# A change to a kernel

A Trainium2 kernel in raw Bass. Each change is traced through the code before it is run; then its result is given, and at the end why.

## The inputs

From the reference program:

~~~python
D_MODEL = 1024
BATCH = 1
SEQ = 512
DEPTH = 1
D_MIX = D_MODEL
DIFF_WIDTH = D_MIX // 2
DIFF_HEADS = 4
DIFF_QK_DIM = 64
DIFF_V_DIM = DIFF_WIDTH // DIFF_HEADS
NSA_WIDTH = D_MIX - DIFF_WIDTH
NSA_HEADS = 8
NSA_HEAD_DIM = NSA_WIDTH // NSA_HEADS
NSA_KV_HEADS = 2
NSA_GROUP = NSA_HEADS // NSA_KV_HEADS
CMP_BLOCK = 32
CMP_STRIDE = 16
CMP_HIDDEN = 256
SEL_BLOCK = 64
SEL_TOPK = 8
N_LOCAL_BLOCKS = 2
FORCE_BONUS = 1000.0
WINDOW = 512
Q_BLOCK = 128
SEL_Q_BLOCK = 32
RMS_EPS = 1e-6
NEG_BIG = -1e30
COL_DIFF_Q = DIFF_HEADS * 2 * DIFF_QK_DIM
COL_DIFF_K = DIFF_HEADS * 2 * DIFF_QK_DIM
COL_DIFF_V = DIFF_WIDTH
COL_DIFF_Z = DIFF_WIDTH
COL_NSA_Q = NSA_WIDTH
COL_NSA_KV = 6 * NSA_KV_HEADS * NSA_HEAD_DIM
COL_NSA_Z = NSA_WIDTH
COL_NSA_GATE = 3 * NSA_HEADS
IN_COLS = COL_DIFF_Q + COL_DIFF_K + COL_DIFF_V + COL_DIFF_Z + COL_NSA_Q + COL_NSA_KV + COL_NSA_Z + COL_NSA_GATE
D_CONV = 512
CONV_K = 3
N_HEADS = 8
HEAD_DIM = 64
D_ATTN = N_HEADS * HEAD_DIM
N_IDX_HEADS = 8
def setup_inputs(seed=0):
    out = dict(first_inputs(seed))
    for name, value in second_inputs(seed + 1).items():
        if name != "x":
            out[name + "_2"] = value
    return out
def setup_inputs(seed=0):
    import zlib
    import numpy as np
    out = dict(_drawn_inputs(seed))
    spreads = {}
    factors = {'norm_g': 2.673,
     'diff_q_norm_g': 4.71,
     'diff_k_norm_g': 5.756,
     'diff_lambda_q1': 34.09,
     'diff_lambda_k2': 3.112,
     'diff_subln_g': 4.824,
     'nsa_q_norm_g': 8.0,
     'nsa_k_norm_g': 8.0,
     'cmp_pos': 3.667,
     'cmp_b1': 8.0,
     'g_mix_2': 2.696,
     'b_gate_2': 8.0,
     'g_ffn_2': 11.792,
     'g_final_2': 7.745,
     'rel_bias_2': 3.434}
    for name, (base, spread) in spreads.items():
        noise = np.random.default_rng([zlib.crc32(name.encode()), seed]).standard_normal(out[name].shape)
        drawn = base * np.exp(spread * noise) if base else spread * noise
        out[name] = __import__('jax').numpy.asarray(drawn.astype(out[name].dtype))
    for name, factor in factors.items():
        out[name] = (out[name] * factor).astype(out[name].dtype)
    return out
~~~

## The kernel

This version passes the check below. Parts that the changes do not touch are left out, as marked.

~~~python
import math
from contextlib import ExitStack
import concourse.bass as bass
import numpy as np
from concourse import mybir
P = 128
T = 512
D = 1024
NT = T // P
ND = D // P
DH = 64
DIFF_HEADS = 4
NSA_HEADS = 8
KVH = 2
GROUP = NSA_HEADS // KVH
CMP_BLOCK, CMP_STRIDE, CMP_HIDDEN = 32, 16, 256
NCMP = (T - CMP_BLOCK) // CMP_STRIDE + 1
NPAIR = CMP_BLOCK // 2
DSA_HEADS = 8
TOPK = min(256, T // 4)
BUCKETS, MAX_EXACT, MAX_DISTANCE = 32, 16, 128
DFF = 2816
NFF = DFF // P
EPS = 1e-6
LAM_INIT = 0.8 - 0.6 * math.exp(0.0)
BIG = 1e30
TAKEN = -3e38
BIASW = 640
C_DQ, C_DK, C_DV, C_DZ, C_NQ, C_KV, C_NZ, C_NG = 0, 512, 1024, 1536, 2048, 2560, 3328, 3840
C_CB, C_CC, C_CX, C_Q, C_K, C_V, C_IQ, C_IK, C_IW, C_GA, C_GB = (
    0, 512, 1024, 1536, 2048, 2112, 2176, 2688, 2752, 2760, 3784)
R_NORM, R_MIX, R_FFN, R_BGATE, R_CONV, R_B1, R_POS = 0, 8, 16, 24, 40, 52, 56
R_GDQ, R_GDK, R_GNQ, R_GKC, R_GKS, R_GKW = 88, 89, 90, 91, 92, 93
NROWS = 94
N_SMALL = 23
K_IDENT, K_ONES, K_MASK, K_CMASK, K_CVALID, K_END = 0, 128, 256, 768, 896, 1024
# ... lines 37 to 55 left out
    def __init__(self, name, parts, nk, width, tiles=None, k0=0, evac=None, first=True, last=True, raw=False,
                 aux=0, act=False):
        self.name, self.parts, self.nk, self.width = name, parts, nk, width
        self.tiles, self.k0, self.evac = tiles, k0, evac
        self.first, self.last, self.raw, self.aux, self.act = first, last, raw, aux, act
def build(nc, a, out):
    F32, F32R, F16 = mybir.dt.float32, mybir.dt.float32r, mybir.dt.float16
    ACT, ALU, AX = mybir.ActivationFunctionType, mybir.AluOpType, mybir.AxisListType
    def rows_of(w, r0, nk, c0, width):
        return w[r0 * P:(r0 + nk) * P, c0:c0 + width].rearrange("(k p) n -> p k n", p=P)
    steps = []
    def feature_units(name, w, c0, n, evac, aux=0, first_index=0):
        for j in range(n):
            steps.append(("unit", Unit(name, [(rows_of(w, 0, ND, c0 + 256 * j, 256), 0, 256)], ND, 256,
                                       tiles=[(0, P, evac, first_index + 2 * j), (P, P, evac, first_index + 2 * j + 1)],
                                       aux=aux)))
    def token_units(name, w, c0, evac, half, ktiles=ND, act=False):
        starts = list(range(0, ktiles, 4))
        for s in starts:
            nk = min(4, ktiles - s)
            steps.append(("unit", Unit(name, [(rows_of(w, s, nk, c0, 512), 0, 512)], nk, 512, k0=s,
                                       evac=(evac, half), first=s == 0, last=s == starts[-1], act=act)))
    w1in, w2in = a["w_in"][0], a["w_in_2"][0]
    def cmp_unit(kv, half):
        w1 = a["cmp_w1"][0, kv].rearrange("(q p) n -> p q n", p=P)
        steps.append(("unit", Unit("cmp_w1", [(w1[:, 8 * half:8 * half + 8, :], 0, CMP_HIDDEN)], 8, CMP_HIDDEN,
                                   k0=8 * half, evac=("hidden", kv), first=half == 0, last=half == 1, raw=True)))
# ... lines 83 to 128 left out
        for half in range(2):
# ... lines 130 to 136 left out
    FFN_STEPS = DFF // 256
# ... lines 138 to 142 left out
    plan = []
    released = []
    units = []
    for kind, body in steps:
        at = dict(unit=n_unit, split=n_split, tile=n_tile, part=n_part, aux=n_aux, h=n_h, act=n_act, res=n_res,
                  sc=n_sc, ve=n_ve)
# ... lines 149 to 213 left out
    with ctx:
        def sb(name, shape, dt=F32):
            return ctx.enter_context(nc.sbuf_tensor(name, shape, dt))
        def sem(name):
            return ctx.enter_context(nc.semaphore(name))
        LRING = 7
# ... lines 220 to 233 left out
        L = sb("L", [P, LRING, T])
        PT = sb("PT", [P, 3, T])
# ... lines 236 to 249 left out
        def region(start, *shape):
            n = int(np.prod(shape))
            v = pool[:, start:start + n]
            if len(shape) == 2:
                v = v.rearrange("p (a b) -> p a b", b=shape[1])
            if len(shape) == 3:
                v = v.rearrange("p (a b c) -> p a b c", b=shape[1], c=shape[2])
            return v
# ... lines 258 to 278 left out
        def gate(j):
            return pool[:, 8192 + T * j:8192 + T * j + T]
        split_sources = dict(nsa=[(nzt[:, m, :], 4 + m) for m in range(4)],
                             branches=[(ya[:, m, :], m) for m in range(4)] + [(ot2[:, m, :], 4 + m) for m in range(4)],
                             merged=[(gate(m), m) for m in range(ND)])
        act = region(0, NFF, T)
        gfin = region(NFF * T, D)
        def causal_window(i):
            return slice(T - P - P * i, T)
        def work_of(i):
            o = {1: 0, 2: 256, 3: 640}[i]
            return work[:, o:o + P * (i + 1)]
        def pm_of(i):
            o = P * (i * (i + 1) // 2)
            return pm[:, o:o + P * (i + 1)]
        bank = [ctx.enter_context(nc.psum_tensor(f"bank{j}", [P, T], F32)) for j in range(8)]
        S_BANKS, O_BANKS = [4, 5, 3], [7, 2]
        ST_MN, ST_SM, ST_R, ST_C = 0, 16, 64, 72
        ST_EPS, ST_NEGLAM, ST_SS, ST_RS, ST_RR, ST_LAM = 80, 81, 84, 64, 92, 96
        ST_CMN, ST_CSM, ST_TOP, ST_DSS = 100, 116, 132, 160
        ST_C2 = 192
        ST_DR = 32
# ... lines 301 to 304 left out
        raw_in = [sem("raw_in0"), sem("raw_in1")]
        hi_done, lo_done = sem("hi_done"), sem("lo_done")
        part_done, tile_done = sem("part_done"), sem("tile_done")
        sc_evac, ve_evac = sem("sc_evac"), sem("ve_evac")
# ... lines 309 to 316 left out
        tr_done, pt_act, pt_dve = sem("tr_done"), sem("pt_act"), sem("pt_dve")
        pv_done, o_free = sem("pv_done"), sem("o_free")
        flat_done, hid_done, z_done = sem("flat_done"), sem("hid_done"), sem("z_done")
        epi_sq, epi_root, epi_done = sem("epi_sq"), sem("epi_root"), sem("epi_done")
        epi_rr, epi_zd = sem("epi_rr"), sem("epi_zd")
        kc_mm, kc_sq, kc_avg, kc_root, kc_done = sem("kc_mm"), sem("kc_sq"), sem("kc_avg"), sem("kc_root"), sem("kc_done")
        c_s, c_lg, c_ex, c_p = sem("c_s"), sem("c_lg"), sem("c_ex"), sem("c_p")
        c_tr, c_pt, c_pv, c_o = sem("c_tr"), sem("c_pt"), sem("c_pv"), sem("c_o")
        attn_done = sem("attn_done")
        hid_mm, zero_done, vc_zero = sem("hid_mm"), sem("zero_done"), sem("vc_zero")
        coef_done, scale_done = sem("coef_done"), sem("scale_done")
        alibi_done = sem("alibi_done")
        st_hi, st_lo = sem("st_hi"), sem("st_lo")
        res_done = sem("res_done")
        rows_done, scratch_in, bias_in = sem("rows_done"), sem("scratch_in"), sem("bias_in")
        iq_done, ik_done = sem("iq_done"), sem("ik_done")
        ix_s, ix_relu, ix_acc, topk_done = sem("ix_s"), sem("ix_relu"), sem("ix_acc"), sem("topk_done")
        q2_done, conv_in, conv_done, gate_done = sem("q2_done"), sem("conv_in"), sem("conv_done"), sem("gate_done")
        branch_done = sem("branch_done")
        gsilu, act_done = sem("gsilu"), sem("act_done")
        a_hi_done, a_lo_done = sem("a_hi_done"), sem("a_lo_done")
        gfin_in, y_done, out_done = sem("gfin_in"), sem("y_done"), sem("out_done")
        bias_dram = nc.dram_tensor("bias_dram", [DSA_HEADS, BIASW], F32, kind="Internal").ap()
        def used(n):
            u = units[n]
            if u.raw:
                return (hid_mm, u.hid) if u.last else (part_done, u.part)
            if u.name != "ffn" and not u.tiles and not u.last:
                return part_done, u.part
            return tile_done, u.tile_end
        frees = dict(aux_free=aux_free, aux_in=aux_in, ve_evac=ve_evac, res_done=res_done, branch_done=branch_done,
                     sc_evac=sc_evac, h_lo_done=h_lo_done, rows_done=rows_done, gsilu=gsilu, act_done=act_done)
        at_attention_1 = next(at for kind, _, at in plan if kind == "attention_1")
        split_units = [u for u in units if not u.raw]
        def slot(t, n, u):
            return t[:, n % 2, 0:u.nk * u.width].rearrange("p (k c) -> p k c", c=u.width)
        last_unit = len(units)
        down_units = [u for u in units if u.act]
        def act_pieces(u):
            o = 4 * (u.act0 % 2)
            return [(o + k, u.k0 + k, 1) for k in range(u.nk)] if u.act0 == 0 else [(o, u.k0, u.nk)]
        def act_done_at(u, j):
            return j + 1 if u.act0 == 0 else down_units[0].nk + u.act0
        def q_stack(h):
            return h_hi[:, h, :]
        def k_stack(br, kv, part):
            return h_lo[:, 4 * br + 2 * kv + part, :]
        def jobs_of(which):
            jobs = []
            if which == "diff":
                for h in range(DIFF_HEADS):
                    for i in range(NT):
                        subs = [dict(q=[dq[:, h, c, P * i:P * i + P]], k=[dk[:, h, :]], bias=alibi(2 * h + 1))
                                for c in range(2)]
                        jobs.append(dict(g=h, i=i, subs=subs, v=[dv[:, j, P * h:P * h + P] for j in range(i + 1)]))
            if which == "nsa":
                for h in range(NSA_HEADS):
                    kv = h // GROUP
                    jobs.append(dict(g=h // 2, i=NT - 1, h=h, br=-1, subs=[], v=[vc[:, kv, :]]))
                    for br in range(2):
                        for i in range(NT):
                            q = q_stack(h)[:, P * i:P * i + P]
                            subs = [dict(q=[q, q], k=[k_stack(br, kv, 0), k_stack(br, kv, 1)], bias=alibi(h))]
                            jobs.append(dict(g=h // 2, i=i, subs=subs, h=h, br=br,
                                             v=[vd[:, br, j, DH * kv:DH * kv + DH] for j in range(i + 1)]))
            if which == "dsa":
                for h in range(DSA_HEADS):
                    for i in range(NT):
                        q = q_stack(h)[:, P * i:P * i + P]
                        subs = [dict(q=[q, q], k=[k_stack(0, 0, 0), k_stack(0, 0, 1)], bias=bh[:, h, :],
                                     select=pm_of(i))]
                        jobs.append(dict(g=h // 2, i=i, subs=subs, h=h, br=0, v=[v2[:, j, :] for j in range(i + 1)]))
            return jobs
        def alibi(m):
            z = (at_attention_1["unit"] + m) % 2
            return raw[:, z, T * (m // 2):T * (m // 2) + T]
        attention = {w: jobs_of(w) for w in ("diff", "nsa", "dsa")}
        sub_n = job_n = group_n = act_pt = dve_pt = scaled = 0
        for w in ("diff", "nsa", "dsa"):
            for m, j in enumerate(attention[w]):
                j["r"], j["n"], j["G"] = sub_n, job_n, group_n + j["g"]
                j["by_act"] = j["i"] in (3, 1) or w == "diff"
                j["last"] = m + 1 == len(attention[w]) or attention[w][m + 1]["g"] != j["g"]
                scaled += w != "diff" and j["subs"] != []
                j["scaled"] = scaled
# ... lines 402 to 405 left out
                job_n += 1
            group_n += attention[w][-1]["g"] + 1
        job_of_sub = [j for w in ("diff", "nsa", "dsa") for j in attention[w] for _ in j["subs"]]
        all_jobs = [j for w in ("diff", "nsa", "dsa") for j in attention[w]]
        def t_bank(n):
            return bank[(6, 1)[n % 2]] if n < len(attention["diff"]) else bank[(6, 1, 0)[n % 3]]
        GROUPS = {"diff": DIFF_HEADS, "nsa": NSA_HEADS // 2, "dsa": DSA_HEADS // 2}
        LAG = {"diff": 2, "nsa": 5, "dsa": 5}
        def stat(base, job, c):
            o = base + 2 * (job["n"] % 8) + c
            return st[:, o:o + 1]
        def sum_of(job, c):
            if len(job["subs"]) == 2 and c == 0:
                return st[:, ST_DR + job["n"]:ST_DR + job["n"] + 1]
            return stat(ST_SM, job, c)
        stack_items = {"nsa": [("k", br, kv) for br in range(2) for kv in range(KVH)] + [("q", h) for h in range(NSA_HEADS)],
                       "dsa": [("k", 0, 0)] + [("q", h) for h in range(DSA_HEADS)]}
        def stacked(which, m):
            items = (stack_items["nsa"] if which == "dsa" else []) + stack_items[which][:m]
            return sum(2 if item[0] == "k" else 1 for item in items)
        def stack_source(which, item):
            if item[0] == "q":
                h = item[1]
                r = DH * (h % 2)
                return (nq if which == "nsa" else q2)[r:r + DH, h // 2, :], r
            if which == "nsa":
                r = DH * item[2]
                return kd[r:r + DH, item[1], :], r
            return k2[0:DH, :], 0
        block = ctx.enter_context(nc.Block())
        @block.sync
        def _(sp):
            def load(u):
                if u.n >= 2:
                    before = units[u.n - 2]
                    if before.raw:
                        sp.wait_ge(*used(u.n - 2))
                    else:
                        sp.wait_ge(lo_done, before.split)
                if u.n == at_attention_1["unit"] + 1:
                    sp.wait_ge(attn_done, 1)
                for src, c0, width in u.parts:
                    sp.dma_start(slot(raw, u.n, u)[:, :, c0:c0 + width], src).then_inc(raw_in[u.n % 2], 16)
            def small_loads():
# ... lines 450 to 456 left out
                def small(dst, src):
                    nonlocal n_small
                    sp.dma_start(dst, src).then_inc(small_in, 16)
                    n_small += 1
                for r, src in rows:
                    small(vec_rows[r:r + src.shape[0], :], src)
                for half in range(2):
                    cols = slice(DH * half, DH * half + DH)
                    small(vec_rows[R_GDQ:R_GDQ + 1, cols], a["diff_q_norm_g"])
                    small(vec_rows[R_GDK:R_GDK + 1, cols], a["diff_k_norm_g"])
                    small(vec_rows[R_GNQ:R_GNQ + 1, cols], a["nsa_q_norm_g"])
                    small(vec_rows[R_GKC:R_GKC + 3, cols], a["nsa_k_norm_g"][0])
                for j, name in enumerate(("diff_lambda_q1", "diff_lambda_k1", "diff_lambda_q2", "diff_lambda_k2")):
                    small(lam_in[:, j, :], a[name].to_broadcast([P, DH]))
                small(gsub[:, :], a["diff_subln_g"].to_broadcast([P, P]))
# ... lines 472 to 479 left out
            sp.dma_start(vec_rows[R_NORM:R_NORM + ND, :], a["norm_g"][0].rearrange("(r c) -> r c", c=P))\
              .then_inc(first_in, 16)
            for kind, body, at in plan:
                if kind == "unit":
                    load(body)
                    if body.n == 0:
                        small_loads()
                if kind == "ffn":
                    wg, wu = a["w_ffn_gate_2"][0], a["w_ffn_up_2"][0]
                    with sp.Fori(0, FFN_STEPS) as f:
                        for j, w in enumerate((wg, wu)):
                            sp.wait_ge(lo_done, f * 2 + (at["split"] - 1 + j))
                            sp.dma_start(raw[:, ffn_slots[j], :].rearrange("p (k c) -> p k c", c=256),
                                         w.rearrange("(k p) n -> p k n", p=P)[:, :, bass.ds(f * 256, 256)])\
# ... lines 494 to 498 left out
            sp.wait_ge(out_done, 16 * NT)
        @block.gpsimd
        def _(pool_e):
            def split_lo(s):
                if s >= len(split_units):
                    return
                u = split_units[s]
                pool_e.wait_ge(hi_done, s + 1)
                size = u.nk * u.width
                nc.gpsimd.tensor_tensor(w_lo[:, s % 2, 0:size], raw[:, u.n % 2, 0:size],
                                        w_hi[:, s % 2, 0:size].bitcast(F32), ALU.subtract).then_inc(lo_done, 1)
            def scale(which):
                for k, job in enumerate(attention[which]):
                    if which == "dsa" and k % 4 == 0 and 3 + k // 4 < len(stack_items["dsa"]):
                        if k > 0:
                            pool_e.wait_ge(scale_done, job["scaled"] - 1)
                        stack_lo("dsa", 3 + k // 4)
                    if not job["subs"]:
                        continue
                    r, n = job["r"], P * (job["i"] + 1)
                    pool_e.wait_ge(coef_done, job["scaled"])
                    nc.gpsimd.tensor_tensor(L[:, r % LRING, 0:n], L[:, r % LRING, 0:n],
                                            stat(ST_C2, job, 0).to_broadcast([P, n]), ALU.mult).then_inc(scale_done, 1)
            def stack_lo(which, m):
                item = stack_items[which][m]
                src, r = stack_source(which, item)
                pool_e.wait_ge(st_hi, m + 1 + (len(stack_items["nsa"]) if which == "dsa" else 0))
                if item[0] == "q":
                    q = q_stack(item[1])
                    pieces = [(q[DH - r:P - r, :], q[r:r + DH, :])]
                else:
                    hi, lo = k_stack(item[1], item[2], 0), k_stack(item[1], item[2], 1)
                    pieces = [(lo[half:half + DH, :], hi[r:r + DH, :]) for half in (0, DH)]
                for j, (lo, hi) in enumerate(pieces):
                    nc.gpsimd.tensor_tensor(lo, src, hi.bitcast(F32), ALU.subtract).then_inc(st_lo, 1)
                    pool_e.wait_ge(st_lo, stacked(which, m) + j + 1)
            zeroed = 0
            def zero(x):
                nonlocal zeroed
                nc.gpsimd.memset(x, 0.0).then_inc(zero_done, 1)
                zeroed += 1
                pool_e.wait_ge(zero_done, zeroed)
            zero(vc[:, :, :])
            zero(dq[DH:P, :, 0, :])
            zero(dq[0:DH, :, 1, :])
            split_lo(0)
            for kind, body, at in plan:
                if kind == "unit" and not body.raw:
                    split_lo(body.split)
                if kind == "small_arrays":
                    pool_e.wait_ge(rows_done, 2)
                    pool_e.dma_start(bias_dram, bias_row[:, 0:BIASW]).then_inc(scratch_in, 16)
                if kind == "attention_1":
                    pool_e.wait_ge(lo_done, at["split"] + 1)
                    for m in (1, 3, 5, 7, 0, 2, 4, 6):
                        nc.gpsimd.tensor_scalar(alibi(m), causal_distance, 2.0 ** -(m + 1), None, ALU.mult)\
                            .then_inc(alibi_done, 1)
                    pool_e.wait_ge(alibi_done, 8)
                    for m in range(len(stack_items["nsa"])):
                        stack_lo("nsa", m)
                    scale("nsa")
                    pool_e.wait_ge(scratch_in, 16)
                    pool_e.wait_ge(attn_done, 1)
                    pool_e.dma_start(bh, bass.AP(bias_dram.tensor, 0, [[1, P], [BIASW, DSA_HEADS], [1, T]]))\
                          .then_inc(bias_in, 16)
                    zero(iq[DH:P, :, 0, :])
                    zero(iq[0:DH, :, 1, :])
                if kind == "attention_2":
                    pool_e.wait_ge(lo_done, at["split"] + 1)
                    for m in range(3):
                        stack_lo("dsa", m)
                    scale("dsa")
                if kind == "ffn":
                    def ffn_lo(j, value):
                        pool_e.wait_ge(hi_done, value)
                        z, w = ffn_slots[j], ffn_ring[j]
                        nc.gpsimd.tensor_tensor(w_lo[:, w, :], raw[:, z, :], w_hi[:, w, :].bitcast(F32),
                                                ALU.subtract).then_inc(lo_done, 1)
                    with pool_e.Fori(0, FFN_STEPS) as f:
                        ffn_lo(1, f * 2 + (at["split"] + 2))
                        ffn_lo(0, f * 2 + (at["split"] + 3))
        @block.scalar
        def _(sc):
            act_fn = nc.scalar.activation
            def split_hi(s):
                if s >= len(split_units):
                    return
                u = split_units[s]
                sc.wait_ge(raw_in[u.n % 2], u.arrived)
                if s >= 2:
                    sc.wait_ge(*used(split_units[s - 2].n))
                size = u.nk * u.width
                act_fn(w_hi[:, s % 2, 0:size], raw[:, u.n % 2, 0:size], ACT.Copy).then_inc(hi_done, 1)
            def split_act_hi(u):
                if u.act0 >= 2:
                    sc.wait_ge(*used(u.n - 2))
                for o, k, nk in act_pieces(u):
                    act_fn(h_hi[:, o:o + nk, :], act[:, k:k + nk, :], ACT.Copy).then_inc(a_hi_done, 1)
            def evacuate(u):
# ... lines 598 to 616 left out
                x = u.aux0
                for j, (c0, m, kind, idx) in enumerate(u.tiles):
                    t = u.tile + j
                    src = bank[t % 4][0:m, :]
# ... lines 621 to 653 left out
            def roots_of(u):
                for j, (c0, m, kind, idx) in enumerate(u.tiles or []):
                    if kind.startswith("norm"):
                        x = u.aux0 + j
                        sc.wait_ge(aux_done, x + 1)
                        act_fn(L[:, x % 4, :], bank[4 + x % 2][:, :], ACT.Sqrt, bias=eps).then_inc(aux_root, 1)
# ... lines 660 to 673 left out
            def stack_hi(which, m):
                item = stack_items[which][m]
                src, r = stack_source(which, item)
                if item[0] == "q":
                    act_fn(q_stack(item[1])[r:r + DH, :], src, ACT.Copy).then_inc(st_hi, 1)
                else:
                    act_fn(k_stack(item[1], item[2], 0)[0:DH, :], src, ACT.Copy)
                    act_fn(k_stack(item[1], item[2], 0)[DH:P, :], src, ACT.Copy).then_inc(st_hi, 1)
            def attend(which, between):
                jobs, lag = attention[which], LAG[which]
                for k in range(len(jobs) + lag + 2):
                    between(k)
                    if 0 <= k - lag < len(jobs) and jobs[k - lag]["by_act"]:
                        job = jobs[k - lag]
                        n, w, rows = job["n"], P * (job["i"] + 1), P if job["subs"] else NCMP
                        sc.wait_ge(tr_done, n + 1)
                        if n >= 3:
                            sc.wait_ge(pv_done, n - 2)
                        act_fn(PT[0:rows, n % 3, 0:w], t_bank(n)[0:rows, 0:w], ACT.Copy).then_inc(pt_act, 1)
                    if k < len(jobs):
                        job = jobs[k]
                        for c in range(len(job["subs"])):
                            r = job["r"] + c
                            n = P * (job["i"] + 1)
                            sc.wait_ge(lg_done, r + 1)
                            act_fn(L[:, r % LRING, 0:n], L[:, r % LRING, 0:n], ACT.Exp, scale=-1.0, bias=stat(ST_MN, job, c),
                                   accum_out=sum_of(job, c)).then_inc(ex_done, 1)
# ... lines 701 to 718 left out
            def diff_norm(k):
                if k == 18:
                    sc.wait_ge(epi_sq, NT)
                    act_fn(st[:, ST_DSS + 16:ST_DSS + 32], st[:, ST_DSS:ST_DSS + 16], ACT.Sqrt, scale=1.0 / P,
                           bias=eps).then_inc(epi_root, 1)
            def dsa_stacks(k):
                m = 3 + k // 4
                if k % 4 == 0 and m < len(stack_items["dsa"]):
                    stack_hi("dsa", m)
# ... lines 728 to 799 left out
                    def ffn_step(f, first=False):
                        sc.wait_ge(raw_in[z1], f * 16 + units[n0 + 1].arrived)
                        sc.wait_ge(tile_done, f * 4 + t0)
                        act_fn(w_hi[:, g1, :], raw[:, z1, :], ACT.Copy).then_inc(hi_done, 1)
                        for j in range(2):
                            sc.wait_ge(tile_done, f * 4 + (t0 + j + 1))
                            if not first:
                                sc.wait_ge(act_done, f * 2)
                            act_fn(L[:, j, :], bank[(t0 + j) % 4][:, :], ACT.Silu).then_inc(gsilu, 1)
                        sc.wait_ge(raw_in[z0], f * 16 + (units[n0].arrived + 16))
                        sc.wait_ge(tile_done, f * 4 + (t0 + 2))
                        act_fn(w_hi[:, g0, :], raw[:, z0, :], ACT.Copy).then_inc(hi_done, 1)
# ... lines 812 to 820 left out
        def _(ve):
            v = nc.vector
            count = [0]
            def chain(ins):
                ins.then_inc(dve_step, 1)
                count[0] += 1
                ve.wait_ge(dve_step, count[0])
            def spread(x, *dims):
                return bass.AP(x.tensor, x.offset, [list(x.ap[0])] + [list(d) for d in dims])
# ... lines 830 to 929 left out
            def convolve():
                for m in range(4):
                    w = [col[:, R_CONV + 4 * k + m:R_CONV + 4 * k + m + 1] for k in range(3)]
                    u_, y_ = cc[:, m, :], cx[:, m, :]
                    chain(v.tensor_tensor(u_, u_, y_, ALU.mult))
                    chain(v.tensor_scalar(y_, u_, w[2], None, ALU.mult))
                    chain(v.scalar_tensor_tensor(y_[:, 1:T], u_[:, 0:T - 1], w[1], y_[:, 1:T], ALU.mult, ALU.add))
                    chain(v.scalar_tensor_tensor(y_[:, 2:T], u_[:, 0:T - 2], w[0], y_[:, 2:T], ALU.mult, ALU.add))
                    v.tensor_tensor(ya[:, m, :], ya[:, m, :], y_, ALU.mult).then_inc(conv_done, 1)
# ... lines 939 to 953 left out
            def combine(job):
                r, n = job["r"], P * (job["i"] + 1)
                ve.wait_ge(ex_done, r + 2)
                c = stat(ST_C2, job, 0)
                chain(v.reciprocal(c, sum_of(job, 1)))
                chain(v.tensor_scalar(c, c, sum_of(job, 0), neglam, ALU.mult, ALU.mult))
                v.scalar_tensor_tensor(L[:, r % LRING, 0:n], L[:, (r + 1) % LRING, 0:n], c, L[:, r % LRING, 0:n],
                                       ALU.mult, ALU.add).then_inc(p_done, 1)
            def coefficient(job):
                c = stat(ST_C2, job, 0)
                ve.wait_ge(ex_done, job["r"] + 1)
                if job["G"] < GROUPS["diff"] + GROUPS["nsa"]:
                    g = 8 * (1 + job["br"]) + job["h"]
                    chain(v.reciprocal(c, sum_of(job, 0)))
                    v.tensor_tensor(c, c, ngt[:, job["i"], g:g + 1], ALU.mult).then_inc(coef_done, 1)
                else:
                    v.reciprocal(c, sum_of(job, 0)).then_inc(coef_done, 1)
            def group_out(which, job):
                G = job["G"]
                O = bank[O_BANKS[G % 2]]
# ... lines 974 to 986 left out
            def attend(which, between):
                jobs, lag = attention[which], LAG[which]
                for k in range(len(jobs) + lag + 2):
                    between(k)
                    if k < len(jobs):
                        logits(jobs[k])
                    if 1 <= k <= len(jobs) and jobs[k - 1]["subs"]:
                        (combine if which == "diff" else coefficient)(jobs[k - 1])
                    if 0 <= k - lag < len(jobs) and not jobs[k - lag]["by_act"]:
                        job = jobs[k - lag]
                        n, w = job["n"], P * (job["i"] + 1)
                        ve.wait_ge(tr_done, n + 1)
                        ve.wait_ge(pv_done, n - 2)
                        v.tensor_copy(PT[:, n % 3, 0:w], t_bank(n)[:, 0:w]).then_inc(pt_dve, 1)
                    if 0 <= k - lag - 2 and jobs[k - lag - 2]["last"]:
                        group_out(which, jobs[k - lag - 2])
            def grid(x):
                return spread(x, [P, GROUP], [32, NT], [1, NCMP])
            def compress_and_stack(k):
# ... lines 1006 to 1013 left out
                if k in (7, 12):
# ... lines 1015 to 1020 left out
                    chain(v.tensor_reduce(out=cmn, in_=l3, axis=AX.X, op=ALU.min))
                    v.tensor_tensor(l3, l3, spread(cmn[:, 0:1], [1, 16], [0, NCMP]), ALU.subtract).then_inc(c_lg, 1)
                if k in (10, 15):
                    b = (10, 15).index(k)
# ... lines 1025 to 1060 left out
            def split_act_lo(u):
                for j, (o, k, nk) in enumerate(act_pieces(u)):
                    ve.wait_ge(a_hi_done, act_done_at(u, j))
                    v.tensor_tensor(h_lo[:, o:o + nk, :], act[:, k:k + nk, :], h_hi[:, o:o + nk, :].bitcast(F32),
                                    ALU.subtract).then_inc(a_lo_done, 1)
            nth_norm, pending = 0, None
            for kind, body, at in plan:
# ... lines 1068 to 1093 left out
                if kind == "transpose":
                    h0 = at["h"]
                    for k in range(body["n"]):
                        g = 1.0 if body["gain"] is None else col[:, body["gain"] + k:body["gain"] + k + 1]
                        ve.wait_ge(h_hi_done, h0 + k + 1)
                        v.scalar_tensor_tensor(h_lo[:, k, :], bank[(at["tile"] + k) % 4][:, :], g,
                                               h_hi[:, k, :].bitcast(F32), ALU.mult, ALU.subtract)\
                            .then_inc(h_lo_done, 1)
                if kind == "small_arrays":
                    small_arrays()
                if kind == "attention_1":
# ... lines 1105 to 1107 left out
                    ve.wait_ge(alibi_done, 8)
                    attend("nsa", diff_norm)
                    ve.wait_ge(o_free, GROUPS["diff"] + GROUPS["nsa"])
                    ve.wait_ge(epi_zd, 3 * NT)
                    v.tensor_copy(st[:, ST_C:ST_C + 1], eps).then_inc(attn_done, 1)
                if kind == "index":
                    ve.wait_ge(aux_free, at["aux"])
                    r = 0
                    for i in range(1, NT):
                        for h in range(DSA_HEADS):
# ... lines 1118 to 1120 left out
                            if h == 0:
                                v.scalar_tensor_tensor(work_of(i), src, iw[:, i, h:h + 1], mask[:, causal_window(i)],
                                                       ALU.mult, ALU.subtract).then_inc(ix_acc, 1)
                            else:
                                ve.wait_ge(ix_acc, r)
# ... lines 1126 to 1129 left out
                    v.tensor_copy(pm_of(0), mask[:, causal_window(0)])
                    for _ in range(TOPK // 8):
                        for i in range(1, NT):
                            ins = v.max(st[:, ST_TOP + 8 * (i - 1):ST_TOP + 8 * i], work_of(i))
                        chain(ins)
                        for i in range(1, NT):
                            ins = v.match_replace(work_of(i), st[:, ST_TOP + 8 * (i - 1):ST_TOP + 8 * i], work_of(i), TAKEN)
                        chain(ins)
                    for i in range(1, NT):
                        ins = v.tensor_scalar(pm_of(i), work_of(i), TAKEN / 2, BIG, ALU.is_gt, ALU.mult)
                    ins.then_inc(topk_done, 1)
                if kind == "attention_2":
                    ve.wait_ge(topk_done, 1)
                    ve.wait_ge(bias_in, 16)
                    attend("dsa", lambda k: None)
                    ve.wait_ge(o_free, sum(GROUPS.values()))
                    v.tensor_copy(st[:, ST_C:ST_C + 1], eps).then_inc(attn_done, 1)
                if kind == "split":
                    for m, (src, k) in enumerate(split_sources[body]):
                        ve.wait_ge(h_hi_done, at["h"] + m + 1)
                        v.tensor_tensor(h_lo[:, k, :], src, h_hi[:, k, :].bitcast(F32), ALU.subtract)\
                            .then_inc(h_lo_done, 1)
                if kind == "ffn":
                    t0 = at["tile"]
                    def ffn_step(f, tile):
                        for j in range(2):
                            ve.wait_ge(tile_done, f * 4 + (t0 + j + 3))
                            ve.wait_ge(gsilu, f * 2 + (j + 1))
                            v.tensor_tensor(tile(j), bank[(t0 + 2 + j) % 4][:, :], L[:, j, :], ALU.mult).then_inc(act_done, 1)
# ... lines 1159 to 1162 left out
        def _(pe):
            mm = nc.tensor.matmul
            def free_bank(t):
                if t >= 4:
                    name, value = released[t - 4]
                    pe.wait_ge(frees[name], value)
            def three(dst, w_pair, h_pair, start, stop):
                for p, (w, h) in enumerate(((0, 0), (0, 1), (1, 0))):
                    ins = mm(dst, w_pair[w], h_pair[h], start=start and p == 0, stop=stop and p == 2)
                return ins
            fresh = [None]
            def main(u, between):
                n = u.n
                if u.raw:
# ... lines 1177 to 1191 left out
                    return
                pe.wait_ge(lo_done, u.split)
                hi, lo = slot(w_hi, u.split - 1, u), slot(w_lo, u.split - 1, u)
                if u.tiles:
                    for j, (c0, m, kind, idx) in enumerate(u.tiles):
                        t = u.tile + j
                        free_bank(t)
                        for k in range(u.nk):
                            if j == 0 and fresh[0] is not None:
                                pe.wait_ge(h_lo_done, fresh[0] + u.k0 + k + 1)
                            h = u.k0 + k
                            ins = three(bank[t % 4][0:m, :], (hi[:, k, c0:c0 + m], lo[:, k, c0:c0 + m]),
                                        (h_hi[:, h, :], h_lo[:, h, :]), k == 0, k == u.nk - 1)
                        ins.then_inc(tile_done, 1)
# ... lines 1206 to 1253 left out
            def attend(which, between):
                jobs, lag = attention[which], LAG[which]
                for k in range(len(jobs) + lag + 2):
                    between(k)
                    if k < len(jobs):
                        job = jobs[k]
                        n = P * (job["i"] + 1)
                        for c, s in enumerate(job["subs"]):
                            r = job["r"] + c
                            if r >= 3:
                                pe.wait_ge(lg_done, r - 2)
                            wide = n if len(s["q"]) == 1 else max(n, 256)
                            for p, (q, kk) in enumerate(zip(s["q"], s["k"])):
                                ins = mm(bank[S_BANKS[r % 3]][:, 0:wide], q, kk[:, 0:wide], start=p == 0,
                                         stop=p == len(s["q"]) - 1)
                            ins.then_inc(s_done, 1)
                    if 0 <= k - lag < len(jobs):
                        job = jobs[k - lag]
                        dst = t_bank(job["n"])
                        n = job["n"]
                        back = 2 if which == "diff" else 1 if n < len(attention["diff"]) + 3 else 3
                        if n >= back:
                            pe.wait_ge(*all_jobs[n - back]["pt"])
                        if not job["subs"]:
                            o = P * (job["h"] // 2)
                            for j in range(NT):
                                ins = nc.tensor.transpose(dst[0:NCMP, P * j:P * j + P],
                                                          pc[:, job["h"] % 2, o + 32 * j:o + 32 * j + NCMP], ident)
                        else:
                            if which == "diff":
                                pe.wait_ge(p_done, job["n"] + 1)
                            else:
                                pe.wait_ge(scale_done, job["scaled"])
                            for j in range(job["i"] + 1):
                                ins = nc.tensor.transpose(dst[:, P * j:P * j + P], L[:, job["r"] % LRING, P * j:P * j + P],
                                                          ident)
                        ins.then_inc(tr_done, 1)
                    if 0 <= k - lag - 2:
                        job = jobs[k - lag - 2]
                        i, G, pt = job["i"], job["G"], PT[:, job["n"] % 3, :]
                        O = bank[O_BANKS[G % 2]]
                        pe.wait_ge(*job["pt"])
                        if G >= 2 and (k - lag - 2 == 0 or jobs[k - lag - 3]["last"]):
                            pe.wait_ge(o_free, G - 1)
                        if which == "diff":
                            for j in range(i + 1):
                                ins = mm(O[:, P * i:P * i + P], pt[:, P * j:P * j + P], job["v"][j], start=j == 0,
                                         stop=j == i)
                        else:
                            rows = slice(DH * (job["h"] % 2), DH * (job["h"] % 2) + DH)
                            if not job["subs"]:
                                ins = mm(O[rows, :], job["v"][0], pt, start=True, stop=False, skip_group_check=True)
                            for j in range(i + 1 if job["subs"] else 0):
                                ins = mm(O[rows, P * i:P * i + P], job["v"][j], pt[:, P * j:P * j + P],
                                         start=which == "dsa" and j == 0, stop=j == i and (which == "dsa" or job["br"] == 1),
                                         skip_group_check=True)
                        ins.then_inc(pv_done, 1)
# ... lines 1311 to 1333 left out
                        pe.wait_ge(c_lg, 1)
                    for g in range(GROUP):
                        h, r = 2 * g + b, DH * b
                        kv = h // GROUP
                        for i in range(NT):
                            o = P * g + 32 * i
                            ins = mm(bank[0][:, o:o + NCMP], nq[r:r + DH, h // 2, P * i:P * i + P],
                                     kc_t[r:r + DH, NCMP * kv:NCMP * kv + NCMP], start=True, stop=True)
                    ins.then_inc(c_s, 1)
            def nothing(k):
                pass
            def dsa_stacks(k):
                if k % 4 == 0 and k < len(attention["dsa"]):
                    pe.wait_ge(st_lo, stacked("dsa", 2 + k // 4))
            pe.wait_ge(first_in, 32)
            nc.tensor.transpose(bank[4][:, 0:ND], vec_rows[0:ND, :], ident[0:ND, 0:ND]).then_inc(col_tr, 1)
            nth_norm = n_attn = 0
            pending = None
            for kind, body, at in plan:
                if kind == "unit":
                    before = pending
                    main(body, lambda: before is not None and second(before))
                    pending = body
                    continue
                if pending is not None:
                    second(pending)
                    pending = None
                if kind == "transpose":
# ... lines 1362 to 1373 left out
                    fresh[0] = at["h"]
                if kind == "split" and body != "nsa":
                    fresh[0] = at["h"]
                if kind == "small_arrays":
# ... lines 1378 to 1385 left out
                if kind == "attention_1":
# ... lines 1387 to 1392 left out
                    attend("diff", compress)
                    pe.wait_ge(st_lo, stacked("dsa", 0))
                    pe.wait_ge(c_p, 2)
                    attend("nsa", nothing)
                if kind == "index":
                    pe.wait_ge(aux_free, at["aux"])
# ... lines 1399 to 1401 left out
                    for i in range(1, NT):
                        for h in range(DSA_HEADS):
# ... lines 1404 to 1408 left out
                            r += 1
                if kind == "attention_2":
                    n_attn += 1
                    for j in range(4):
# ... lines 1413 to 1415 left out
                if kind == "ffn":
                    n0, t0, s0 = at["unit"], at["tile"], at["split"]
                    def ffn_step(f, first=False):
                        for j in range(2):
                            pe.wait_ge(lo_done, f * 2 + (s0 + j + 1))
                            hi = w_hi[:, ffn_ring[j], :].rearrange("p (k c) -> p k c", c=256)
                            lo = w_lo[:, ffn_ring[j], :].rearrange("p (k c) -> p k c", c=256)
# ... lines 1423 to 1438 left out
_INS = ["x", "norm_g", "w_in", "diff_q_norm_g", "diff_k_norm_g", "diff_lambda_q1", "diff_lambda_k1",
# ... lines 1440 to 1442 left out
def kernel(**inputs):
# ... lines 1444 to 1449 left out
    ins = {name: nc.dram_tensor(f"in_{name}", x.shape, mybir.dt.from_np(x.dtype), kind="ExternalInput").ap()
           for name, x in arrays.items()}
    out = nc.dram_tensor("out_0", (1, T, D), mybir.dt.float32, kind="ExternalOutput").ap()
# ... lines 1453 to 1456 left out
~~~

## The check

Each version is built for the chip and then run in the instruction-level simulator with its race detector on. The run must end, and the outputs must be finite and agree with the reference within bounds. A version can fail by a data race, a semaphore race, a deadlock, NaN or inf, wrong values, a read of memory that it has not written, or a refusal by the build. The simulator fills memory that was never written with NaN and refuses most reads of bytes that still belong to an earlier tile.

## Change 1, to the kernel above

~~~diff
--- before.py
+++ after.py
@@ -347,6 +347,7 @@
         frees = dict(aux_free=aux_free, aux_in=aux_in, ve_evac=ve_evac, res_done=res_done, branch_done=branch_done,
                      sc_evac=sc_evac, h_lo_done=h_lo_done, rows_done=rows_done, gsilu=gsilu, act_done=act_done)
         at_attention_1 = next(at for kind, _, at in plan if kind == "attention_1")
+        at_attention_2 = next(at for kind, _, at in plan if kind == "attention_2")
         split_units = [u for u in units if not u.raw]
         def slot(t, n, u):
             return t[:, n % 2, 0:u.nk * u.width].rearrange("p (k c) -> p k c", c=u.width)
@@ -432,6 +433,14 @@
                 r = DH * item[2]
                 return kd[r:r + DH, item[1], :], r
             return k2[0:DH, :], 0
+        def lower_pieces(which, m):
+            item = stack_items[which][m]
+            src, r = stack_source(which, item)
+            if item[0] == "q":
+                q = q_stack(item[1])
+                return [(q[DH - r:P - r, :], src, q[r:r + DH, :].bitcast(F32))]
+            hi, lo = k_stack(item[1], item[2], 0), k_stack(item[1], item[2], 1)
+            return [(lo[half:half + DH, :], src, hi[r:r + DH, :].bitcast(F32)) for half in (0, DH)]
         block = ctx.enter_context(nc.Block())
         @block.sync
         def _(sp):
@@ -512,6 +521,8 @@
                     if which == "dsa" and k % 4 == 0 and 3 + k // 4 < len(stack_items["dsa"]):
                         if k > 0:
                             pool_e.wait_ge(scale_done, job["scaled"] - 1)
+                        else:
+                            pool_e.wait_ge(lo_done, at_attention_2["split"] + 1)
                         stack_lo("dsa", 3 + k // 4)
                     if not job["subs"]:
                         continue
@@ -520,17 +531,9 @@
                     nc.gpsimd.tensor_tensor(L[:, r % LRING, 0:n], L[:, r % LRING, 0:n],
                                             stat(ST_C2, job, 0).to_broadcast([P, n]), ALU.mult).then_inc(scale_done, 1)
             def stack_lo(which, m):
-                item = stack_items[which][m]
-                src, r = stack_source(which, item)
                 pool_e.wait_ge(st_hi, m + 1 + (len(stack_items["nsa"]) if which == "dsa" else 0))
-                if item[0] == "q":
-                    q = q_stack(item[1])
-                    pieces = [(q[DH - r:P - r, :], q[r:r + DH, :])]
-                else:
-                    hi, lo = k_stack(item[1], item[2], 0), k_stack(item[1], item[2], 1)
-                    pieces = [(lo[half:half + DH, :], hi[r:r + DH, :]) for half in (0, DH)]
-                for j, (lo, hi) in enumerate(pieces):
-                    nc.gpsimd.tensor_tensor(lo, src, hi.bitcast(F32), ALU.subtract).then_inc(st_lo, 1)
+                for j, (lo, src, hi) in enumerate(lower_pieces(which, m)):
+                    nc.gpsimd.tensor_tensor(lo, src, hi, ALU.subtract).then_inc(st_lo, 1)
                     pool_e.wait_ge(st_lo, stacked(which, m) + j + 1)
             zeroed = 0
             def zero(x):
@@ -564,9 +567,6 @@
                     zero(iq[DH:P, :, 0, :])
                     zero(iq[0:DH, :, 1, :])
                 if kind == "attention_2":
-                    pool_e.wait_ge(lo_done, at["split"] + 1)
-                    for m in range(3):
-                        stack_lo("dsa", m)
                     scale("dsa")
                 if kind == "ffn":
                     def ffn_lo(j, value):
@@ -1139,6 +1139,10 @@
                         ins = v.tensor_scalar(pm_of(i), work_of(i), TAKEN / 2, BIG, ALU.is_gt, ALU.mult)
                     ins.then_inc(topk_done, 1)
                 if kind == "attention_2":
+                    for m in range(3):
+                        ve.wait_ge(st_hi, len(stack_items["nsa"]) + m + 1)
+                        for lo, src, hi in lower_pieces("dsa", m):
+                            v.tensor_tensor(lo, src, hi, ALU.subtract).then_inc(st_lo, 1)
                     ve.wait_ge(topk_done, 1)
                     ve.wait_ge(bias_in, 16)
                     attend("dsa", lambda k: None)
~~~

### Trace

1. The diff, hunk by hunk.
 - `at_attention_2` is a new name for the plan record of attention_2.
 - `lower_pieces(which, m)` gathers the (destination, source, high part) triples. The destinations are `h_lo` for keys and the other half of `h_hi` for queries.
 - In `scale`, k = 0 of "dsa" gains `pool_e.wait_ge(lo_done, at_attention_2["split"] + 1)`.
 - `stack_lo` on gpsimd uses `lower_pieces`. Its increments of `st_lo` and its waits stay.
 - At attention_2 gpsimd loses the `lo_done` wait and `stack_lo("dsa", 0..2)`.
 - At attention_2 the Vector engine gains those three items: waits on `st_hi`, subtractions, and increments of `st_lo`.

2. Does the new wait refer to a known value? `at_attention_2["split"]` is the same record that the removed `at["split"]` read in the `attention_2` branch. On gpsimd the order was wait, items 0 to 2, then item 3. It is now wait, then item 3, because `scale("dsa")` at k = 0 satisfies `3 + 0 < 9`. The value and place suit gpsimd.

3. Does `lower_pieces` give the same operands? The items are `("k",0,0)`, `("q",0)`, `("q",1)`.
 - m = 0: source `k2[0:DH]`, r = 0, high part partitions 0-63 of `h_lo[:,0]`, destinations partitions 0-63 and 64-127 of `h_lo[:,1]`.
 - m = 1: r = 0, source `q2[0:64, 0]`, high part `h_hi[0:64, 0]`, destination `h_hi[64:128, 0]`.
 - m = 2: r = 64, source `q2[64:128, 0]`, high part `h_hi[64:128, 1]`, destination `h_hi[0:64, 1]`.

 Shapes are [64, 512] throughout, and the bitcast has moved inside the helper. The addresses match the old ones.

4. Are these subtractions legal on the Vector engine? Everything is SBUF and 4-byte. The Trainium skill's VectorE page describes a hang when two SBUF tensor inputs start in different quadrants. Here source and high part both start at partition r (0/0, 0/0, 0/0, 64/64), so no instruction is of that kind. Only the output moves quadrant. Closed.

5. Who writes the inputs before the Vector engine reads them? The high parts come from `stack_hi`, each ending in `.then_inc(st_hi, 1)`. There are 4 + 8 = 12 nsa items, so the Vector waits are 13, 14, 15 for m = 0, 1, 2. The key item makes two ACT copies, with the increment on the second; ScalarE's queue is strict FIFO, and gpsimd relied on the same value. The source `q2`/`k2` is read by ACT before `st_hi` rises; ACT's waits before `stack_hi` are in the left-out lines. No fault follows from the printed lines here.

6. The count of `st_lo`. The nsa part gives 4 keys × 2 + 8 queries = 16 increments, all gpsimd, each followed by `pool_e.wait_ge(st_lo, ...)`. `stacked("dsa", 0)` = 16, m = 1: 18, m = 2: 19, m = 3: 20, m = 4: 21. The Vector engine adds 2 + 1 + 1 = 4 (17 to 20, if it runs first). Gpsimd's item 3 adds one and then waits for 20 + 0 + 1 = 21. The totals agree, so the final values are right.

7. Is there a deadlock? Gpsimd at item 3 waits for 21 and so needs the four Vector increments. Those need `st_hi` at 13 to 15, from ACT before item 3, whose wait is 3 + 1 + 12 = 16. The Vector block stands before its waits on `topk_done` and `bias_in`; `bias_in` comes from a DMA that gpsimd issues in its attention_1 branch, already past. No printed wait closes a cycle.

8. Does anything put gpsimd's increment for item 3 after the Vector engine's four? Before that subtraction gpsimd waits on:
 - `pool_e.wait_ge(lo_done, at_attention_2["split"] + 1)`, a semaphore that gpsimd itself raises;
 - `pool_e.wait_ge(st_hi, 16)`, raised by ACT.

 ACT raises `st_hi` to 16 in `dsa_stacks(0)`, called as `between(0)` before any `lg_done` wait of that loop. `stack_hi` itself holds no wait. Even if a left-out ACT wait concerns `topk_done`, the Vector engine raises that before its four new subtractions. The wait for 21 on gpsimd comes after its own increment, so it orders only item 4 and later. Nothing printed orders item 3's increment with the four.

9. Which waits can see the mixture? On PE, `dsa_stacks(0)` waits `st_lo >= stacked("dsa", 2)` = 19, meant as 16 + two key pieces + query 0. Before the change gpsimd made each increment in order, so 19 had one meaning. Now the sequence can be: gpsimd item 3 gives 17, Vector key pieces give 18 and 19, and PE passes while query 0's lower half is unwritten. At k = 4 PE waits for 20, meant to include query 1; the same extra increment can supply it.

10. Is the early gpsimd increment only theoretical? In the plan, the Vector engine's index work comes first: `TOPK // 8` = 16 rounds of `v.max` and `match_replace` over three blocks, with chained waits. Gpsimd has no index branch in the printed code; when it reaches item 3 is subject to ACT. Early arrival is not settled by this, and in either arrival order the two engines' increments stay unordered.

11. The consequence in data. PE's first dsa job reads `q_stack(0)` = `h_hi[:, 0, :]`, all 128 partitions, against `k_stack`. The Vector engine writes `h_hi[64:128, 0, :]` for m = 1. With 19 met early, read and write of those bytes are unordered too. That access follows the ambiguous wait, so the semaphore fault is met first.

12. Remaining places. After gpsimd passes 21, item 4 is gated by `scale_done` and later increments are gpsimd's alone, in order. PE's `pe.wait_ge(st_lo, stacked("dsa", 0))` = 16 before nsa attention precedes the new increments: the Vector engine reaches them only after its nsa `o_free` wait, which needs PE's nsa work. That wait closes cleanly.

13. Weighing. Operands, counts and totals hold, and no cycle appears. The fault is that `st_lo` is raised by the Vector engine (four times) and by gpsimd (item 3) without an order, while PE's waits for 19 and 20 take values that either set can supply. This holds on every schedule. The data race on `h_hi[:, 0, :]` is its result and ranks second. The forecast is that the race detector reports a semaphore race on `st_lo`.

Verdict before the run: it fails with a semaphore race (chance of passing: 4 in 100).

### Result

The version failed with a semaphore race.

~~~text
SemaphoreRace: PE (I-6985) waits for semaphore $170 st_lo >= 19, which can be met by DVE (I-3152) (incremented it to 17), DVE (I-3153) (incremented it to 18), DVE (I-3155) (incremented it to 19) and also by DVE (I-3152) (incremented it to 17), DVE (I-3153) (incremented it to 18), Pool (I-523) (incremented it to 21): on hardware the wait may pass after either.
~~~

## Trying a fix

Steps 8 and 9 found it: PE's `st_lo >= 19` should count DVE's 17, 18 and 19, but Pool's item-3 increment, to 21 in this run, can replace DVE's third. Pool needs a wait for `stacked("dsa", 3)` = 20 before item 3, covering PE's later wait for 20 too.

~~~diff
--- before.py
+++ after.py
@@ -524,4 +524,5 @@
                         else:
                             pool_e.wait_ge(lo_done, at_attention_2["split"] + 1)
+                            pool_e.wait_ge(st_lo, stacked("dsa", 3))
                         stack_lo("dsa", 3 + k // 4)
                     if not job["subs"]:
~~~

The 16 nsa increments and the Vector engine's four make 20, so gpsimd's next increment follows everything that PE's waits for 19 and 20 count. No new cycle should arise: gpsimd already needed those four for its wait for 21. The remaining risk is a hidden data race from the Vector engine's new writes, if left-out waits protected only gpsimd; the `st_hi` waits likely carry ACT's ordering over, so passing is favoured. Chance of passing: 88 in 100.

The patched version passed the check.

The pass confirms that waiting for 20 before item 3 cures the race on `st_lo`; the patched version was not run on a chip. DVE keeps the four moved subtractions, but gpsimd's item 3 can no longer overlap them. The forecast's "likely" about `st_hi` rested on left-out ACT lines, which the pass does not show.

## Why change 1 failed

An increment that a wait did not count is safe when ordered after the wait or after the increments that it counted. Before the change gpsimd alone raised `st_lo`, waiting after each piece.

A chip would be exposed too: the Trainium skill's architecture page says engines synchronize only through semaphores. With gpsimd early, PE can read `h_hi[:, 0, :]` before DVE writes partitions 64 to 127. That order was not run.

The trace in hindsight. The last sentence of step 9, and step 13 where it repeats it, are false about the wait for 20. At k = 3 PE waits for `lg_done` of the first dsa job, whose logits the Vector engine computes after its four subtractions, so at k = 4 all four increments have already come (the lines that raise `lg_done` are left out). Only the wait for 19 was open to both sets. For the same reason the try's sentence that Pool needs a wait for 20 asks for more than PE's wait for 19 does, which counts only DVE's first three increments; a wait for 19 on gpsimd was not run. Step 8 and the rest of step 9 decided the case. Recounted, 16, 19, 20 and 21 hold.

Steps 5, 8 and 10 leaned in part on left-out lines or plan order. Gpsimd arriving early (step 10) was not run, since in the simulated order its increment came last. Step 11's unordered access to `h_hi[:, 0, :]` is closed in the patched version, where 19 again means both key pieces and query 0.

To carry over. When part of a series of increments moves to another engine while the rest stays, check every intermediate wait value on that semaphore, not only the total: an increment that a wait does not count is safe when ordered after that wait or after the increments that it counts.
